# A change to a kernel

A Trainium2 kernel in raw Bass. Each change is traced through the code before it is run; then its result is given, and at the end why.

## The inputs

From the reference program:

~~~python
D_MODEL = 1024
BATCH = 1
SEQ = 256
DEPTH = 2
HEAD_DIM = 64
MIX_WIDTH = D_MODEL
N_HEADS_A = (MIX_WIDTH // 2) // (2 * HEAD_DIM)
DV_A = 2 * HEAD_DIM
N_HEADS_B = (MIX_WIDTH // 2) // HEAD_DIM
DILATED_PATTERNS = ((128, 1), (512, 4), (2048, 16))
N_HEADS_C = (MIX_WIDTH // 2) // HEAD_DIM
MOBA_BLOCK = 256
MOBA_TOPK = 3
MOBA_Q_CHUNK = 16
N_HEADS_D = (MIX_WIDTH // 2) // HEAD_DIM
FORGET_BIAS_INIT = 4.0
Q_BLOCK = 128
NUM_BUCKETS = 32
MAX_DISTANCE = 128
N_BIAS_HEADS = max(N_HEADS_A + N_HEADS_B, N_HEADS_C)
D_FF = -(-8 * D_MODEL // (3 * 256)) * 256
LN_EPS = 1e-5
DEEPNORM_ALPHA = (2 * DEPTH) ** 0.25
DEEPNORM_BETA = (8 * DEPTH) ** -0.25
ATTN_SCALE = HEAD_DIM ** -0.5
AB_SIZES = [N_HEADS_A * 2 * HEAD_DIM, N_HEADS_A * 2 * HEAD_DIM, N_HEADS_A * DV_A,
            N_HEADS_B * HEAD_DIM, N_HEADS_B * HEAD_DIM, N_HEADS_B * HEAD_DIM]
CD_SIZES = [N_HEADS_C * HEAD_DIM] * 3 + [N_HEADS_D * HEAD_DIM] * 3 + [N_HEADS_D]
IN_AB = sum(AB_SIZES)
NA_KH = 8
def setup_inputs(seed=0):
    out = dict(first_inputs(seed))
    for name, value in second_inputs(seed + 1).items():
        if name != "x":
            out[name + "_2"] = value
    return out
def setup_inputs(seed=0):
    import zlib
    import numpy as np
    out = dict(_drawn_inputs(seed))
    spreads = {}
    factors = {'b_ada': 3.955,
     'diff_subln_g': 8.0,
     'forget_b': 32.056,
     'b_ada_2': 2.797,
     'norm_g_2': 8.0,
     'qk_norm_g_2': 8.0,
     'na_rpb_2': 8.0,
     'wa_sink_2': 8.0}
    for name, (base, spread) in spreads.items():
        noise = np.random.default_rng([zlib.crc32(name.encode()), seed]).standard_normal(out[name].shape)
        drawn = base * np.exp(spread * noise) if base else spread * noise
        out[name] = jnp.asarray(drawn.astype(out[name].dtype))
    for name, factor in factors.items():
        out[name] = (out[name] * factor).astype(out[name].dtype)
    return out
~~~

## The kernel

This version passes the check below. Parts that the changes do not touch are left out, as marked.

~~~python
from contextlib import ExitStack
import numpy as np
import concourse.bass as bass
from concourse import mybir
F32 = mybir.dt.float32
F32R = mybir.dt.float32r
ALU = mybir.AluOpType
ACT = mybir.ActivationFunctionType
AX = mybir.AxisListType
P = 128
D = 1024
NT = D // P
T = 256
DFF = 2816
NF = DFF // P
DEPTH = 2
HD = 64
CW = 256
KC = 8
PIECE = 2
SPLIT = 4
# ... lines 22 to 31 left out
AK = KC * CW // AW
AG = KC // AK
# ... lines 34 to 49 left out
    for kv in range(2):
# ... lines 51 to 87 left out
    def __init__(self, sem, credit=0):
        self.sem, self.total, self.credit = sem, credit, credit
    def take(self, n):
        at = self.total
        self.total += n
        return at
class At:
    def __init__(self, reg, u, unroll, n):
        self.reg, self.u, self.unroll, self.n = reg, u, unroll, n
    def __call__(self, f):
        first = f(self.u)
        if self.reg is None:
            return first
        steps = [f(self.u + self.unroll * k) for k in range(self.n)]
        by = steps[1] - steps[0]
        assert all(b - a == by for a, b in zip(steps, steps[1:])), steps
        return self.reg * by + first if by else first
def each(eng, lo, hi, unroll, body, chain=None, links=0):
    for s in range(lo, hi):
        body(At(None, s, 1, 1))
class Chain:
    def __init__(self, eng, sem):
        self.eng, self.sem, self.k, self.reg, self.per = eng, sem, 0, None, 0
# ... lines 111 to 119 left out
    def wait(self, k):
        self.eng.wait_ge(self.sem, self.reg * self.per + k if self.reg is not None else k)
    def link(self, ins):
        self.wait(self.mark(ins))
class Chunk:
    def __init__(self, n, kind, weight, k0, kt, c0, cw, order):
        self.n, self.kind, self.weight = n, kind, weight
        self.k0, self.kt, self.c0, self.cw, self.order = k0, kt, c0, cw, order
        self.pieces = []
class Piece:
    def __init__(self, g, chunk, k0, kt):
        self.g, self.chunk, self.k0, self.kt = g, chunk, k0, kt
class Stage:
    def __init__(self, kind, *, ada=None, bias=None, bias_in=None, chunks=None, diff=None,
                 first=None, gain=None, gain_b=None, gate=None, groups=None, h_wait=None, half=None, hidden=None,
                 hi=None, host=None, items=None, koff=None, ktile=None, last_ln=None, layer=None, hosted=None,
# ... lines 136 to 142 stand in the diff
        self.hi, self.host, self.items, self.koff, self.ktile = hi, host, items, koff, ktile
        self.last_ln, self.layer, self.hosted, self.mm, self.n = last_ln, layer, hosted, mm, n
        self.name, self.nblk, self.need, self.normed, self.o_wait, self.out = name, nblk, need, normed, o_wait, out
        self.pairs, self.q_in, self.qoff, self.qtile, self.ready = pairs, q_in, qoff, qtile, ready
        self.rmm, self.ro, self.root, self.rows, self.sums, self.scale = rmm, ro, root, rows, sums, scale
# ... lines 148 to 154 stand in the diff
class Item:
    def __init__(self, what, chunk, grp, host, n):
        self.what, self.chunk, self.grp, self.host, self.n = what, chunk, grp, host, n
class Rows:
    def __init__(self, chunks, host, grp):
        self.chunks, self.host, self.grp = chunks, host, grp
class Half:
    def __init__(self, n, p, qt, nb, q, k, qoff, koff, vblk, vcol, vw, vrow, bias, sink, diff, out):
        self.n, self.p, self.qt, self.nb, self.q, self.k = n, p, qt, nb, q, k
        self.qoff, self.koff, self.vblk, self.vcol, self.vw, self.vrow = qoff, koff, vblk, vcol, vw, vrow
# ... lines 165 to 167 left out
class Step:
    def __init__(self, g, u, host, gg, ug):
        self.g, self.u, self.host, self.gg, self.ug = g, u, host, gg, ug
# ... lines 171 to 174 left out
def _build(nc, ctx, a, c, out):
# ... lines 176 to 180 left out
    HH = sb("H_hi", [P, NT, 2 * T], F32R)
    HL = sb("H_lo", [P, NT, 2 * T], F32R)
    RAWS = sb("raw_weights", [P, RAW, KC * CW])
    WH = sb("weight_hi", [P, SPLIT, PIECE * CW], F32R)
    WL = sb("weight_lo", [P, SPLIT, PIECE * CW], F32R)
# ... lines 186 to 222 left out
    AH = region("hidden_hi", [P, NF, 2 * T], F32R)
    AL = region("hidden_lo", [P, NF, 2 * T], F32R)
# ... lines 225 to 264 left out
    BANK = [ctx.enter_context(nc.psum_tensor(f"bank{b}", [P, 512], F32)) for b in range(8)]
    PAIR = [(BANK[0], BANK[1]), (BANK[2], BANK[3])]
# ... lines 267 to 273 left out
    lo_done = (sem("lo_done_even"), sem("lo_done_odd"))
# ... lines 275 to 295 left out
    qn_sq, qn_sums, qn_root = Tally(sem("qknorm_sq")), Tally(sem("qknorm_sums")), Tally(sem("qknorm_root"))
# ... lines 297 to 301 left out
    second = Tally(sem("second_map_scaled"))
# ... lines 303 to 309 left out
    CHUNKS, PIECES, GROUPS, ADA = [], [], [], []
# ... lines 311 to 314 left out
    def chunk(kind, w, k0, kt, c0, cw=CW, order=None):
        ch = Chunk(len(CHUNKS), kind, w, k0, kt, c0, cw, order)
# ... lines 317 to 332 left out
    ADA_CHUNKS = [24, 24, 36, 36]
    def vectors(ch):
        m, at = ch.order
        return 1 if m < 2 or (m == 3 and at * AW >= 5 * D) else 2
    def ada_chunk():
        m, k = ada_at["m"], ada_at["c"]
        ch = chunk("a", view(W["ada"][m]), AK * (k % AG), AK, AW * (k // AG), AW, order=(m, k // AG))
        ADA.append(ch)
        ada_at["c"] += 1
        if ada_at["c"] == ADA_CHUNKS[m]:
            ada_at.update(m=m + 1, c=0)
        return ch
    PLAN = []
# ... lines 346 to 362 left out
    def item_tiles(it):
        kind = it.what[0]
        return [12] if kind == "kv" else [(0 if kind == "q" else 8) + it.what[1] + j for j in range(2)] \
            if kind in "qk" else []
    def add(kind, **k):
        now = dict(h_wait=h_ready.total, o_wait=o_done.total, x=x_ready.total,
                   bias_in=bias_in.total, last_ln=False)
        PLAN.append(Stage(kind, **{**now, **k}))
        return PLAN[-1]
    def ada_run(n):
        add("ada", chunks=[ada_chunk() for _ in range(n)], hosted=len(ADA))
    def need(ada, last):
        n = sum(ADA_CHUNKS[:ada]) + D // CW * (last + 1)
        assert n <= len(ADA), (n, len(ADA))
        return n // AG
    def mod(kind, ada, shift, scale, n, gain=None, gain_b=None, last_ln=False):
        s = add(kind, ada=ada, shift=shift, scale=scale, n=n, gain=gain, gain_b=gain_b, last_ln=last_ln,
                need=None if last_ln else need(ada, max(shift, scale)))
        if kind != "mod":
# ... lines 382 to 384 left out
            if kind == "ln":
                s.mean, s.cen = mean_mm.take(1), centred.take(8)
        if kind == "ln":
            s.x_out = x_ready.take(1)
        if not last_ln:
            s.src = mod_src.take(8) if kind != "mod" else None
            s.hi, s.t2, s.h = (t.take(8) for t in (mod_hi, mod_t2, h_ready))
    def ffn(w_in, w_out, n, ada, gate, half, hosted, first):
# ... lines 393 to 399 stand in the diff
        add("ffn_in", hosted=done, n=n, steps=steps, silu=silu_g.take(11), a32=act32.take(11), hi=act_hi.take(11),
            ready=act_ready.take(11), host=host)
# ... lines 402 to 408 stand in the diff
            need=need(ada, gate))
    def w_out(w, n, ada, gate, first, hosted):
        groups = [Rows(chunks=[chunk("g", view(w), 0, KC, CW * m)], host=ada_chunk() if m < hosted else None,
                       grp=group("dve")) for m in range(4)]
        all_hosted = len(ADA) if ada == 3 else None
        add("proj", hosted=all_hosted, n=n, groups=groups, ada=ada, gate=gate, half=False, hidden=False, first=first,
            ready=o_done.total, x_out=x_ready.take(1),
            need=need(ada, gate))
    def qkv(w, items, n, hosted, q_n, layer):
        st = add("qkv", n=n, items=[], ready=h_ready.total, first=n == T, layer=layer)
        for c0, what in items:
            if what[0] == "forget":
# ... lines 421 to 427 stand in the diff
        if layer >= 2:
            st.sq, st.sums, st.root, st.rstd = qn_sq.take(13), qn_sums.take(13), qn_root.take(4), qn_rstd.take(4)
            st.rows = {t: q_n if t < 8 else n for t in range(13)}
            st.mm, st.take = {}, {}
            for at in sorted(QK_AT):
                for what in QK_AT[at]:
                    if what[0] in ("spread", "rope", "dup"):
                        st.mm[what], st.take[what] = qn_mm.take(1), qn_read.take(1)
            st.bias_in = bias_in.total + 16 * 34
        st.hosted = len(ADA)
        state.update(q_in=st.done, normed=None, hosted=st.hosted)
    def heads(qtile, ktile, vcol, out, bias, sink=None, diff=False, nblk=lambda qt: 4, qoff=0, koff=0, vblk=0,
              vrow=640, vw=P):
        return [Half(n=0, p=p, qt=qt, nb=nblk(qt), q=qtile(p), k=ktile(p), qoff=qoff, koff=koff, vblk=vblk,
                     vcol=vcol(p), vw=vw, vrow=vrow, bias=bias and (lambda hh, p=p, qt=qt: bias(p, hh, qt)),
                     sink=None if sink is None else sink(p), diff=diff, out=out(p))
                for p in range(4) for qt in range(2)]
    def attention(halves, sub=None):
        s = add("attn", halves=halves, sub=sub, **state)
        s.bias_in = bias_in.total
        for n, h in enumerate(halves):
# ... lines 449 to 451 left out
            h.sk = sink_done.take(2) if h.sink is not None else None
            h.pb = probs.take(h.units)
            h.second = second.take(1) if h.diff else None
            h.pv = pv_done.take(1)
            h.o = o_done.take(1) if h.qt else o_done.total
        for n, h in enumerate(halves):
            h.tu, h.cp = turned.take(h.slots), copied.take(h.slots)
            if sub and n == sub[1]:
                s.sub_cp = copied.take(2)
        at = 0
# ... lines 462 to 464 left out
    def causal_heads(q, k, vcol, out_tile, bias, diff=False):
# ... lines 466 to 490 left out
    add("bias", what="t5", rows=(12, 8), take=bias_in.take(16 * 9))
    attention(causal_heads(0, 0, 0, 0, t5(lambda p, hh: 2 * p + hh))
              + causal_heads(4, 4, 512, 4, lambda p, hh, qt: CAUSAL[:, T - P * (qt + 1):T]))
    FORGET = PLAN[-1].halves[8:]
    w_out(a["w_o"][1], T, 1, 2, True, 3)
    mod("ln", 1, 3, 4, T, gain=16, gain_b=48)
    ffn(a["w_ffn_in"][1], a["w_ffn_out"][1], T, 1, 5, False, True, True)
    mod("ln", 1, 0, 0, T, gain=24, gain_b=56, last_ln=True)
    for l in range(DEPTH):
        last = l == DEPTH - 1
        n = 2 * T
        mod("rms", 2 + l, 0, 1, n, gain=64 + 24 * l)
        ffn(a["w_ffn_up_2"][l, 0], a["w_ffn_down_2"][l, 0], n, 2 + l, 2, True, True, False)
        mod("rms", 2 + l, 3, 4, n, gain=64 + 24 * l + 8)
        qkv(a["w_in_2"][l],
            [(1024, ("k", 0)), (2048, ("kv",)), (1280, ("k", 2)), (512, ("q", 4)), (768, ("q", 6)), (0, ("q", 0)),
             (256, ("q", 2)), (1536, ("v", 0)), (1792, ("v", 256))], n, 2 if last else 5, T if last else n, 2 + l)
        add("bias", what="na", layer=l, take=bias_in.take(16 * 34))
        state["normed"] = qn_read.total
        halves = heads(lambda p: p, lambda p: p, lambda p: P * p, lambda p: p,
                       lambda p, hh, qt: BT[:, 512 * (2 * p + hh) + T * qt:512 * (2 * p + hh) + T * qt + T])
        halves += heads(lambda p: 4 + p, lambda p: 5 + p // 2, lambda p: 512 + HD * (p // 2), lambda p: 4 + p,
                        lambda p, hh, qt: WINDOW[:, qt, :], sink=lambda p: 8 * l + 2 * p, vw=HD)
        if not last:
            one = dict(nblk=lambda qt: 2, qoff=T, koff=T, vblk=2, bias=None)
            halves += heads(lambda p: p, lambda p: p, lambda p: P * p, lambda p: p, **one)
            halves += heads(lambda p: 4 + p, lambda p: 5 + p // 2, lambda p: 512 + HD * (p // 2), lambda p: 4 + p,
                            sink=lambda p: 8 * l + 2 * p, vw=HD, **one)
        attention(halves)
        n2 = T if last else 2 * T
        w_out(a["w_out_2"][l], n2, 2 + l, 5, False, 4)
        mod("rms", 2 + l, 6, 7, n2, gain=64 + 24 * l + 16)
# ... lines 523 to 528 stand in the diff
        eng.wait_ge(landed[f(at.u).n % RAW], at(lambda s: 16 * (f(s).n // RAW + 1)))
    def wait_split(eng, at, f):
        eng.wait_ge(lo_done[f(at.u).g % 2], at(lambda s: f(s).g // 2 + 1))
    def split_low(eng, at, f):
        p = f(at.u)
        ch = p.chunk
# ... lines 535 to 539 left out
    def ahead(at, f, split, late):
        p = f(at.u)
        if p.g + SPLIT >= len(PIECES):
            return
        if PIECES[p.g + SPLIT].chunk.n - p.chunk.n > RAW:
            late.append(p.g + SPLIT)
        else:
            split(at, lambda s: PIECES[f(s).g + SPLIT])
    def wait_slot(eng, at, f):
        if f(at.u).n < RAW:
            return
        before = lambda s: CHUNKS[f(s).n - RAW]
        if before(at.u).kind == "g":
            wait_split(eng, at, lambda s: before(s).pieces[-2])
            if at.reg is not None:
                eng.sem_inc(sp_waited, 1)
            wait_split(eng, at, lambda s: before(s).pieces[-1])
        else:
            eng.wait_ge(ada_used, at(lambda s: before(s).raw_order + 1))
        if at.reg is not None:
            eng.sem_inc(sp_waited, 1)
    def unroll(s):
        return 4 if s.host else 2
# ... lines 563 to 568 left out
    def _(sp):
        def load(at, f):
            ch = f(at.u)
            wait_slot(sp, at, f)
            src = ch.weight[:, ch.k0:ch.k0 + ch.kt, bass.ds(at(lambda s: f(s).c0), ch.cw)]
            sp.dma_start(raw_ap(ch.n, ch.kt, ch.cw), src).then_inc(landed[ch.n % RAW], 16)
        def load_one(ch):
            load(At(None, 0, 1, 1), lambda s: ch)
# ... lines 577 to 585 stand in the diff
            step(At(None, 10, 1, 1))
        def bias(s, part, parts):
            if part == 0:
                sp.wait_ge(skew_out, 48)
                sp.wait_ge(region_free, 1)
                sp.wait_ge(h_ready.sem, s.h_wait)
                if s.what == "na":
                    sp.wait_ge(na_out, 16)
            if s.what == "t5":
                h0, n = s.rows
                tiles = [(CAUSAL[:, :], c["neg_causal"])]
                for r in range(0, P, T5_COPIES):
                    src = bass.AP(t5_dram.tensor, h0 * BIAS_L + P - 1 - r,
                                  [[N_T5 * BIAS_L - 1, T5_COPIES], [BIAS_L, n], [1, T]])
                    tiles.append((BT[r:r + T5_COPIES, 0:n * T].rearrange("p (h k) -> p h k", h=n), src))
            else:
                tiles, row = [], NA_ROWS * NA_WIDTH
                for q in range(4):
                    half, qt = q % 2, q // 2
                    for h in range(NA_H):
                        src = bass.AP(na_dram.tensor, (s.layer * NA_H + h) * row + (3 - q) * NA_WIDTH + 63,
                                      [[NA_LINE - 1, 64], [NA_WIDTH, 4], [1, 64]])
                        dst = BT[64 * half:64 * half + 64, 512 * h + T * qt:512 * h + T * qt + T]
                        tiles.append((dst.rearrange("p (i k) -> p i k", i=4), src))
                if part == 0:
# ... lines 611 to 614 left out
            for dst, src in tiles[len(tiles) * part // parts:len(tiles) * (part + 1) // parts]:
                sp.dma_start(dst, src).then_inc(bias_in.sem, 16)
        for s, after in zip(PLAN, PLAN[1:] + [None]):
            if s.kind == "ada":
                for ch in s.chunks:
# ... lines 620 to 641 left out
    def _(pool):
# ... lines 643 to 680 left out
        def ffn_in(s):
            def step(at):
                t = at(lambda k: 2 * k)
                pool.wait_ge(act_hi.sem, at(lambda k: s.hi + k + 1))
                pool.tensor_tensor(AL[:, bass.ds(t, 2), 0:s.n], T2[:, :, 0:s.n],
                                   AH[:, bass.ds(t, 2), 0:s.n].bitcast(F32), ALU.subtract
                                   ).then_inc(act_ready.sem, 1)
            each(pool, 0, 10, unroll(s), step)
            step(At(None, 10, 1, 1))
        for s in PLAN:
# ... lines 691 to 701 left out
            elif s.kind == "attn":
                if s.sub:
# ... lines 704 to 707 left out
    def _(pe):
        closed, one = {"at": 0}, At(None, 0, 1, 1)
        def mm(o, w, x, start, stop):
            return pe.matmul(o, w, x, start=start, stop=stop, skip_group_check=True)
        def product(o, kt, wh, wl, xh, xl, start, stop):
            mm(o, wh, xh, start, False)
            mm(o, wh, xl, False, False)
            return mm(o, wl, xh, False, stop)
        def ada(at, f):
            close(f(at.u).raw_order)
# ... lines 718 to 721 left out
        def sum_rows(g):
            nv = vectors(ADA[AG * g])
# ... lines 724 to 728 left out
                    ins = mm(B_ADA[:, j * nv + v:j * nv + v + 1],
                             ACC[:, g % 2, v, j * P:(j + 1) * P], ones[:, 0:1], True, True)
            ins.then_inc(ada_sum, 1)
        def wait_bank(at, f):
            g = f(at.u)
# ... lines 734 to 742 stand in the diff
                for k in range(pc.kt):
                    kk = k_base + pc.k0 + k
                    if ready:
                        ready(kk)
                    for j in range(width):
                        ins = product(PAIR[grp.n % 2][j][:, 0:n], kk, wh[:, k, j * P:(j + 1) * P],
                                      wl[:, k, j * P:(j + 1) * P], xh[:, kk, 0:n], xl[:, kk, 0:n],
                                      kk == 0, kk == kt_all - 1)
                    if left:
                        ins = left(wh, wl, k, kk)
                ins.then_inc(piece_used.sem, 1)
                if hook:
                    hook(i)
        def tokens(ch, grp, n, col, cw, bank_of, at_col):
            def part(wh, wl, k, kk):
                for tt in range(n // P):
                    o = bank_of(tt)[:, at_col(tt):at_col(tt) + cw]
                    first = kk == 0 and at_col(tt) == 0
                    h, lo = HH[:, kk, tt * P:(tt + 1) * P], HL[:, kk, tt * P:(tt + 1) * P]
                    mm(o, h, wh[:, k, col:col + cw], first, False)
                    mm(o, h, wl[:, k, col:col + cw], False, False)
                    ins = mm(o, lo, wh[:, k, col:col + cw], False, kk == KC - 1)
                return ins
            return part
        def modulated(last):
            return lambda kk: pe.wait_ge(h_ready.sem, last - NT + kk + 1)
        def qk_norm(s, i, j):
            for what in QK_AT.get((i, j), ()):
                kind, t = what
                if kind == "sums":
                    if t:
                        pe.wait_ge(qn_root.sem, s.root + t)
                    for k, tile in enumerate(ROUNDS[t]):
                        pe.wait_ge(qn_sq.sem, s.sq + ROUND_END[t] - len(ROUNDS[t]) + k + 1)
# ... lines 777 to 779 left out
                elif kind in ("spread", "rope", "dup"):
                    pe.wait_ge(qn_read.sem, s.take[what] - 1)
                    o = B_T[s.take[what] % 2]
                    if kind == "spread":
                        (r, k), w = place(t), s.rows[t]
                        pe.wait_ge(spread_in, 16 * 5 * (s.layer - 1))
# ... lines 786 to 788 left out
                    elif kind == "rope":
                        pe.wait_ge(qn_read.sem, s.take["spread", t] + 1)
                        ins = mm(o[:, 0:T], rotate[:, :], qk_tile(t)[:, 0:T], True, True)
                    else:
                        pe.wait_ge(qn_read.sem, s.take["rope", 12] + 1)
                        ins = mm(o[:, :], dup[t][:, :], KB[:, 4, :], True, True)
                    ins.then_inc(qn_mm.sem, 1)
# ... lines 796 to 802 stand in the diff
                    for k in range(KC):
                        ins = product(B_STAT[0:8, 0:T], k, FH[:, k, :], FL[:, k, :], HH[:, k, 0:T], HL[:, k, 0:T],
# ... lines 805 to 833 stand in the diff
        def proj(s, norm):
            xh, xl, kt = (AH, AL, NF) if s.hidden else (HH, HL, NT)
            if not s.hidden:
                pe.wait_ge(o_done.sem, s.ready)
            def hidden(kk):
                if kk % 2 == 0:
                    pe.wait_ge(act_ready.sem, s.ready - NF // 2 + kk // 2 + 1)
            def two(at):
                for b in range(2):
                    grp = lambda k: s.groups[2 * k + b]
                    wait_bank(at, lambda k: grp(k).grp)
                    for j in range(len(grp(0).chunks)):
                        features(at, lambda k: grp(k).chunks[j], grp(at.u).grp, kt, KC * j, xh, xl, s.n,
                                 ready=hidden if s.hidden and at.u == 0 and b == 0 else None)
                    if grp(at.u).host:
                        ada(at, lambda k: grp(k).host)
                    if b or at.u:
                        sums(norm, 2 * at.u + b - 1, s.groups[2 * at.u + b - 1].grp.done)
            for k in range(2):
                two(At(None, k, 1, 1))
            if s.hosted:
                close(s.hosted)
        def setup():
# ... lines 857 to 866 left out
            for i, b in enumerate(TURN_BANKS):
# ... lines 868 to 902 left out
        def attn(s):
# ... lines 904 to 961 left out
            pe.wait_ge(ada_out, s.hosted // AG)
# ... lines 963 to 981 left out
        for before, s, after in zip([None] + PLAN, PLAN, PLAN[1:] + [None]):
# ... lines 983 to 1001 left out
    def _(act):
        chain = Chain(act, act_chain)
        late = list(range(SPLIT))
        one = At(None, 0, 1, 1)
        def split(at, f):
            p = f(at.u)
            ch = p.chunk
            wait_landed(act, at, lambda s: f(s).chunk)
# ... lines 1010 to 1055 left out
        def squares(s, m, done):
            if s.kind == "rms":
# ... lines 1058 to 1060 left out
        def stats(s, before):
            act.wait_ge(x_ready.sem, s.x)
            for t in range(6 if s.kind == "rms" and before.kind == "proj" else 0, NT):
                if s.kind == "ln":
# ... lines 1065 to 1067 left out
            bank, eps = (B_T[0], EPS[:, 0:1]) if s.kind == "ln" else (B_STAT, EPS[:, 1:2])
            act.activation(RB[:, 0:s.n], bank[:, 0:s.n], ACT.Sqrt, bias=eps, scale=1.0 / D).then_inc(rstd_sq.sem, 1)
        def modulate(s):
            act.wait_ge(ada_out, s.need)
            ad = AD[s.ada]
            def tile(at):
                par, t = at.u % 2, at(lambda k: k)
                if s.kind != "mod":
                    act.wait_ge(mod_src.sem, at(lambda k: s.src + k + 1))
                wait_apart(act, h_ready.sem, at(lambda k: s.h + k - 1), act_waited)
                for v in range(s.n // T):
                    cols = slice(v * T, v * T + T)
                    src = T1[:, par, cols] if s.kind == "rms" else \
                        X[:, bass.ds(t, 1), cols].rearrange("p o n -> p (o n)")
                    sc = GS[:, bass.ds(t, 1), v] if s.kind == "rms" else ad[:, bass.ds(at(lambda k: 8 * s.scale + k), 1), v]
# ... lines 1083 to 1088 stand in the diff
            for j, t in enumerate(item_tiles(it)):
                (r, k), w = place(t), s.rows[t]
                if r:
                    act.wait_ge(qn_sums.sem, s.sums + ROUND_END[r - 1])
                act.activation(SQUARES[k][:, 0:w], pair[j][:, 0:w], ACT.Square).then_inc(qn_sq.sem, 1)
        def qk_roots(s, i, j):
# ... lines 1095 to 1101 left out
                                   ).then_inc(qn_root.sem, 1)
        def qkv(s):
            if s.layer == 0:
                act.wait_ge(skew_out, 48)
            for i, it in enumerate(s.items):
# ... lines 1107 to 1113 stand in the diff
                used(one, lambda _: it.chunk.pieces[-1])
                pair, kind, n = PAIR[it.grp.n % 2], it.what[0], it.n
                if kind in "qk":
                    dst, t = (QB if kind == "q" else KB), it.what[1]
                    for j in range(2):
                        ins = act.activation(dst[:, t + j, 0:n], pair[j][:, 0:n], ACT.Copy,
                                             scale=-SCALE if s.first and kind == "q" else 1.0)
                elif kind == "v":
                    row = D if s.first else 640
                    v = VB[:, 0:n // P * row].rearrange("p (b n) -> p b n", n=row)
                    for j in range(n // T):
                        ins = act.activation(v[:, 2 * j:2 * j + 2, it.what[1]:it.what[1] + CW],
                                             pair[j][:, :].rearrange("p (b n) -> p b n", b=2), ACT.Copy)
                else:
                    v = VB[:, :].rearrange("p (b n) -> p b n", n=640)
                    act.activation(KB[:, 4, :], pair[0][:, :], ACT.Copy)
                    ins = act.activation(v[:, :, 512:640], pair[1][:, :].rearrange("p (b n) -> p b n", b=4),
                                         ACT.Copy)
                if s.layer >= 2:
                    qk_squares(s, it)
                ins.then_inc(ev_act.sem, 1)
        def ffn_in(s):
            n = s.n
            def hidden_hi(at):
                t = at(lambda k: 2 * k)
                wait_apart(act, act32.sem, at(lambda k: s.a32 + k + 1), act_waited)
# ... lines 1140 to 1146 stand in the diff
                act.activation(T1[:, 0, 0:n], PAIR[gg.n % 2][0][:, 0:n], ACT.Silu)
# ... lines 1148 to 1154 stand in the diff
            step(At(None, 10, 1, 1))
        def proj(s, norm):
            for m, g in enumerate(s.groups):
                for ch in g.chunks:
                    for p in ch.pieces:
                        ahead(one, lambda _: p, split, late)
                    if m and ch is g.chunks[0]:
                        squares(norm, m - 1, s.groups[m - 1].grp.done)
# ... lines 1163 to 1168 left out
        def attn(s):
            hs = s.halves
            def exp(h):
                first = 2 * (h.n % 2)
                act.wait_ge(nmax.sem, h.mx + 1)
                if h.sink is not None:
# ... lines 1175 to 1178 left out
                for hh in range(2) if h.sink is not None else ():
                    act.activation(ES[:, first + hh:first + hh + 1], SINK[:, h.sink + hh:h.sink + hh + 1], ACT.Exp,
                                   bias=NM[:, first + hh:first + hh + 1]).then_inc(sink_done.sem, 1)
                for hh in range(2):
                    j, nk = first + hh, P * h.nb
# ... lines 1184 to 1219 left out
        for before, s, after in zip([None] + PLAN, PLAN, PLAN[1:] + [None]):
# ... lines 1221 to 1242 left out
    def _(dve):
        chain = Chain(dve, dve_chain)
        late = list(range(SPLIT))
        closed = {"read": 0, "acc": [0, 0]}
        one = At(None, 0, 1, 1)
        def split(at, f):
            split_low(dve, at, f)
        def flush():
            while late:
                g = late.pop(0)
                split(one, lambda _: PIECES[g])
        def used(at, f):
            dve.wait_ge(piece_used.sem, at(lambda s: f(s).g + SPLIT + 1))
        def ada(at, f, part=0, parts=1):
            ch = f(at.u)
            g, first = ch.raw_order // AG, ch.raw_order % AG * AK
            if part == 0:
                if first and g > closed["read"]:
                    close(ch.raw_order)
                wait_landed(dve, at, f)
                if first == 0 and g >= 2:
                    dve.wait_ge(ada_sum, g - 1)
            w, nv = raw_ap(ch.n, AK, AW), vectors(ch)
            for k in range(AK * part // parts, AK * (part + 1) // parts):
                for v in range(nv):
                    acc = ACC[:, g % 2, v, :]
                    i = first + k if ch.order[0] < 2 else 8 + 2 * (first + k) + v
                    if first + k == 0:
                        ins = dve.tensor_scalar(acc, w[:, k, :], SILU_C[:, i:i + 1], None, ALU.mult)
                    else:
                        chain.wait(closed["acc"][v])
                        ins = dve.scalar_tensor_tensor(out=acc, in0=w[:, k, :], scalar=SILU_C[:, i:i + 1], in1=acc,
                                                       op0=ALU.mult, op1=ALU.add)
                    closed["acc"][v] = chain.mark(ins)
# ... lines 1277 to 1282 stand in the diff
                ahead(at, lambda k: f(k).pieces[i], split, late)
                if host:
                    ada(at, host, i, n)
                if hook:
                    hook(i)
# ... lines 1288 to 1291 left out
        def columns(g):
            m, at = ADA[AG * g].order
            nv, n = vectors(ADA[AG * g]), AW // P
# ... lines 1295 to 1345 left out
        def norm(s):
            n, ad = s.n, AD[s.ada]
            rms = s.kind == "rms"
# ... lines 1349 to 1352 left out
            if s.kind == "ln":
# ... lines 1354 to 1358 left out
            if s.kind != "mod":
                dve.wait_ge(rstd_sq.sem, s.rstd + 1)
                chain.link(dve.reciprocal(RB[:, 0:n], RB[:, 0:n]))
            linked = s.kind == "ln"
            def tile(at):
                par, t = at.u % 2, at(lambda k: k)
                x = flat(X[:, bass.ds(t, 1), 0:n])
                if s.kind != "mod":
# ... lines 1367 to 1369 left out
                    if rms:
# ... lines 1371 to 1379 left out
                    dve.wait_ge(mod_src.sem, at(lambda k: s.src + k + 1))
                for v in range(n // T):
                    cols = slice(v * T, v * T + T)
                    src = T1[:, par, cols] if rms else flat(X[:, bass.ds(t, 1), cols])
                    sc = GS[:, bass.ds(t, 1), v] if rms else ad[:, bass.ds(at(lambda k: 8 * s.scale + k), 1), v]
# ... lines 1385 to 1398 stand in the diff
                pair = PAIR[s.steps[at.u].ug.n % 2]
                for j in range(2):
                    ins = dve.tensor_tensor(T2[:, j, 0:n], T1[:, j, 0:n], pair[j][:, 0:n], ALU.mult)
                ins.then_inc(act32.sem, 1)
                dve.wait_ge(act32.sem, at(lambda k: s.a32 + k + 1))
                dve.sem_inc(ev_dve.sem, 1)
            each(dve, 0, 11, 2, step)
            if s.hosted:
                close(s.hosted)
        def proj(s):
            n, ad = s.n, AD[s.ada]
            dve.wait_ge(ada_out, s.need)
            for m, g in enumerate(s.groups):
                for ch in g.chunks:
                    ahead_of(one, lambda _: ch, (lambda _: g.host) if g.host and ch is g.chunks[-1] else None)
                used(one, lambda _: g.chunks[-1].pieces[-1])
                pair = PAIR[g.grp.n % 2]
# ... lines 1416 to 1418 left out
                if s.first:
                    for j in range(2):
                        t = 2 * m + j
                        ins = dve.tensor_scalar(T2[:, j, 0:n], pair[j][:, 0:n], ad[:, 8 * s.gate + t, :], None, ALU.mult)
# ... lines 1423 to 1425 left out
                else:
                    for j in range(2):
                        t = 2 * m + j
                        for v in range(n // T):
                            cols = slice(v * T, v * T + T)
                            gate = GS[:, t, v:v + 1] if s.half else ad[:, 8 * s.gate + t, v:v + 1]
                            ins = dve.scalar_tensor_tensor(out=X[:, t, cols], in0=pair[j][:, cols], scalar=gate,
                                                           in1=X[:, t, cols], op0=ALU.mult, op1=ALU.add)
                chain.link(ins)
                dve.sem_inc(g.grp.tally.sem, 1)
# ... lines 1436 to 1461 left out
        def qk_norm(s, i, j):
            for what in QK_AT.get((i, j), ()):
# ... lines 1464 to 1474 left out
                elif kind != "sums":
                    o = B_T[s.take[what] % 2]
                    dve.wait_ge(qn_mm.sem, s.mm[what] + 1)
# ... lines 1478 to 1490 left out
        def attn(s):
            dve.wait_ge(bias_in.sem, s.bias_in)
            hs = s.halves
            def maxima(h):
                first, nk = 2 * (h.n % 2), P * h.nb
# ... lines 1496 to 1520 left out
            def row_scale(h):
                both = slice(2 * (h.n % 2), 2 * (h.n % 2) + 2)
# ... lines 1523 to 1527 left out
                first, nk = 2 * (h.n % 2), P * h.nb
                if h.diff:
                    p1 = PR[:, first + 1, 0:nk]
                    dve.tensor_scalar(p1, p1, RI[:, first + 1:first + 2], LAM[:, 4:5], ALU.mult, ALU.mult
                                      ).then_inc(second.sem, 1)
# ... lines 1533 to 1537 left out
            def join(h):
                first, nk = 2 * (h.n % 2), P * h.nb
                dve.wait_ge(second.sem, h.second + 1)
                dve.scalar_tensor_tensor(out=PR[:, first, 0:nk], in0=PR[:, first, 0:nk], scalar=RI[:, first:first + 1],
                                         in1=PR[:, first + 1, 0:nk], op0=ALU.mult, op1=ALU.add).then_inc(probs.sem, 1)
            def take(h, pair):
# ... lines 1544 to 1547 left out
                else:
                    hi, lo = HH[:, h.out, h.qoff:h.qoff + T], HL[:, h.out, h.qoff:h.qoff + T]
# ... lines 1550 to 1553 left out
            for i, h in enumerate(hs):
# ... lines 1555 to 1561 left out
                if s.sub and i == s.sub[2]:
                    sub_norm()
            take(hs[-1], (len(hs) - 1) // 2)
        for s in PLAN:
            if s.kind == "setup":
                setup()
            elif s.kind == "ada":
                for ch in s.chunks:
                    ada(one, lambda _, ch=ch: ch)
                    if ch is s.chunks[3]:
                        lambdas()
                close(s.hosted)
                flush()
            elif s.kind in ("mod", "ln", "rms"):
                if s.need:
                    dve.wait_ge(ada_out, s.need)
                norm(s)
            elif s.kind == "qkv":
                for i, it in enumerate(s.items):
# ... lines 1581 to 1586 stand in the diff
                    close(s.hosted)
            elif s.kind == "ffn_in":
                ffn_in(s)
            elif s.kind == "proj":
                proj(s)
            elif s.kind == "attn":
                attn(s)
            elif s.kind == "finish":
# ... lines 1595 to 1600 left out
def kernel(**inputs):
# ... lines 1602 to 1609 left out
    for name, v in shape_constants().items():
# ... lines 1611 to 1617 left out
~~~

## The check

Each version is built for the chip and then run in the instruction-level simulator with its race detector on. The run must end, and the outputs must be finite and agree with the reference within bounds. A version can fail by a data race, a semaphore race, a deadlock, NaN or inf, wrong values, a read of memory that it has not written, or a refusal by the build. The simulator fills memory that was never written with NaN and refuses most reads of bytes that still belong to an earlier tile. The race detector takes semaphore waits and drains, with what follows from them, as order. Queue order serves between TensorE's matmuls and transposes, except in the row-tile case below; on another engine it does not order a compute instruction's write after an earlier compute instruction's read, whatever the distance. It also counts as data races, when nothing orders them, two engines on one PSUM bank and 32-partition quadrant, reads included; two matmuls from different row tiles of one tiling mode into one bank and quadrant; and two Pool instructions in which different Q7 cores both read or both write the same 16 partitions, the cores being counted from each operand's start partition. A wait on an engine's compute instruction covers its earlier compute instructions. Most reads of SBUF or PSUM bytes last written under another tensor's name are refused, padding included.

## Change 1, to the kernel above

~~~diff
--- before.py
+++ after.py
@@ -136,7 +136,7 @@
                  mm=None, n=None, name=None, nblk=None, need=None, normed=None, o_wait=None, out=None, pairs=None,
                  q_in=None, qoff=None, qtile=None, ready=None, rmm=None, ro=None, root=None, rows=None, sums=None, scale=None,
                  shift=None, silu=None, sink=None, sq=None, steps=None, take=None, unroll=None, vblk=None,
-                 vcol=None, vrow=None, vw=None, what=None, x=None, x_out=None, a32=None, halves=None, sub=None):
+                 vcol=None, vrow=None, vw=None, what=None, lead=None, x=None, x_out=None, a32=None, halves=None, sub=None):
         self.kind, self.ada, self.bias, self.bias_in = kind, ada, bias, bias_in
         self.chunks, self.diff, self.first, self.gain, self.gain_b = chunks, diff, first, gain, gain_b
         self.gate, self.groups, self.h_wait, self.half, self.hidden = gate, groups, h_wait, half, hidden
@@ -148,7 +148,7 @@
         self.shift, self.silu, self.sink, self.sq, self.steps = shift, silu, sink, sq, steps
         self.take, self.unroll, self.vblk, self.vcol, self.vrow = take, unroll, vblk, vcol, vrow
         self.vw, self.what, self.x, self.x_out, self.a32 = vw, what, x, x_out, a32
-        self.halves, self.sub = halves, sub
+        self.halves, self.sub, self.lead = halves, sub, lead
 class Group:
     def __init__(self, n, tally, done):
         self.n, self.tally, self.done = n, tally, done
@@ -393,7 +393,7 @@
         steps, host = [], hosted
         for s in range(NF // 2):
             g = chunk("g", view(w_in), 0, KC, CW * s)
-            a1 = ada_chunk() if host and len(ADA) < sum(ADA_CHUNKS) else None
+            a1 = ada_chunk() if s and host and len(ADA) < sum(ADA_CHUNKS) else None
             u = chunk("g", view(w_in), 0, KC, DFF + CW * s)
             steps.append(Step(g=g, u=u, host=a1, gg=group("act"), ug=group("dve")))
         done = len(ADA) if steps[-1].host is None and host else None
@@ -402,7 +402,7 @@
         groups = []
         for m in range(4):
             cs = [chunk("g", view(w_out), k, min(KC, NF - k), CW * m) for k in range(0, NF, KC)]
-            groups.append(Rows(chunks=cs, host=ada_chunk() if steps[-1].host and m < 3 else None,
+            groups.append(Rows(chunks=cs, host=ada_chunk() if steps[-1].host else None,
                                grp=group("dve")))
         add("proj", n=n, groups=groups, ada=ada, gate=gate, half=half, hidden=True, first=first,
             ready=act_ready.total, x_out=x_ready.take(1),
@@ -421,7 +421,7 @@
                 st.items.append(Item(what=what, chunk=None, grp=None, host=None, n=n))
             else:
                 ch = chunk("g", view(w), 0, KC, c0)
-                host = ada_chunk() if len(st.items) < hosted else None
+                host = ada_chunk() if 0 < len(st.items) <= hosted else None
                 st.items.append(Item(what=what, chunk=ch, grp=group("act"), host=host,
                                      n=q_n if what[0] == "q" else n))
         st.done = ev_act.total
@@ -523,6 +523,17 @@
         ffn(a["w_ffn_up_2"][l, 1], a["w_ffn_down_2"][l, 1], n2, 2 + l, 8, True, True, False)
     add("finish")
     assert len(ADA) == sum(ADA_CHUNKS), len(ADA)
+    for s, after in zip(PLAN, PLAN[1:]):
+        if after.kind in ("ffn_in", "qkv") and s.kind in ("mod", "ln", "rms"):
+            s.lead = (after.steps[0].g, after.steps[0].u) if after.kind == "ffn_in" else \
+                (after.items[0].chunk, after.items[1].chunk)
+            at = s.lead[0].pieces[0].g
+            PIECES[at:at + 8] = [c.pieces[i] for i in range(4) for c in s.lead]
+    for k, p in enumerate(PIECES):
+        p.g = k
+    def lead_split(s, t, split_next):
+        if s.lead and t >= 3 and t < 7:
+            split_next(s.lead[t % 2 ^ 1].pieces[(t - 3) // 2])
     def raw_ap(n, kt, cw):
         return RAWS[:, n % RAW, 0:kt * cw].rearrange("p (t n) -> p t n", t=kt)
     def wait_landed(eng, at, f):
@@ -577,9 +588,12 @@
         def ffn_in(s):
             def step(at):
                 load(at, lambda k: s.steps[k].g)
+                if at.u == 0:
+                    load(at, lambda k: s.steps[k].u)
                 if s.steps[at.u].host:
                     load(at, lambda k: s.steps[k].host)
-                load(at, lambda k: s.steps[k].u)
+                if at.u:
+                    load(at, lambda k: s.steps[k].u)
             step(At(None, 0, 1, 1))
             step(At(None, 1, 1, 1))
             each(sp, 2, 10, unroll(s), step)
@@ -734,9 +748,11 @@
             if g.n >= 2:
                 before = lambda s: GROUPS[f(s).n - 2]
                 pe.wait_ge(before(at.u).tally.sem, at(lambda s: before(s).done))
-        def features(at, f, grp, kt_all, k_base, xh, xl, n, width=2, left=None, ready=None, hook=None):
+        def features(at, f, grp, kt_all, k_base, xh, xl, n, width=2, left=None, ready=None, hook=None, only=None):
             ch = f(at.u)
             for i, pc in enumerate(ch.pieces):
+                if only is not None and i != only:
+                    continue
                 wait_split(pe, at, lambda s: f(s).pieces[i])
                 wh = WH[:, pc.g % SPLIT, :].rearrange("p (t n) -> p t n", n=CW)
                 wl = WL[:, pc.g % SPLIT, :].rearrange("p (t n) -> p t n", n=CW)
@@ -796,7 +812,6 @@
         def qkv(s):
             for i, it in enumerate(s.items):
                 ch, grp = it.chunk, it.grp
-                ready = modulated(s.ready) if it is s.items[0] else None
                 hook = (lambda j: qk_norm(s, i, j)) if s.layer >= 2 else None
                 if it.what[0] == "forget":
                     pe.wait_ge(fg_lo, 1)
@@ -805,29 +820,49 @@
                                       k == 0, k == KC - 1)
                     ins.then_inc(fg_mm, 1)
                     continue
+                pair = PAIR[grp.n % 2]
+                if i < 2:
+                    wait_bank(one, lambda _: grp)
+                    if i == 0:
+                        continue
+                    both = s.items[0:2]
+                    for k in range(KC // PIECE):
+                        for m, b in enumerate(both):
+                            part = tokens(b.chunk, b.grp, s.n, P, P, lambda tt: PAIR[b.grp.n % 2][1], lambda tt: P * tt) \
+                                if b.what[0] == "kv" else None
+                            features(one, lambda _: b.chunk, b.grp, KC, 0, HH, HL, b.n, 1 if part else 2, part,
+                                     ready=modulated(s.ready) if m == 0 else None, only=k)
+                    if it.host:
+                        ada(one, lambda _: it.host)
+                    continue
                 wait_bank(one, lambda _: grp)
-                pair = PAIR[grp.n % 2]
                 if it.what[0] == "v":
                     part = tokens(ch, grp, s.n, 0, CW, lambda tt: pair[tt // 2], lambda tt: CW * (tt % 2))
                     features(one, lambda _: ch, grp, KC, 0, HH, HL, s.n, 0, part, hook=hook)
-                elif it.what[0] == "kv":
-                    part = tokens(ch, grp, s.n, P, P, lambda tt: pair[1], lambda tt: P * tt)
-                    features(one, lambda _: ch, grp, KC, 0, HH, HL, s.n, 1, part, ready=ready, hook=hook)
                 else:
-                    features(one, lambda _: ch, grp, KC, 0, HH, HL, it.n, ready=ready, hook=hook)
+                    features(one, lambda _: ch, grp, KC, 0, HH, HL, it.n, hook=hook)
                 if it.host:
                     ada(one, lambda _: it.host)
             if s.hosted:
                 close(s.hosted)
         def ffn_in(s):
-            def step(at, ready=None):
+            def first(at, ready):
+                st = s.steps[at.u]
                 wait_bank(at, lambda k: s.steps[k].gg)
-                features(at, lambda k: s.steps[k].g, s.steps[at.u].gg, KC, 0, HH, HL, s.n, ready=ready)
+                wait_bank(at, lambda k: s.steps[k].ug)
+                for k in range(KC // PIECE):
+                    features(at, lambda k: s.steps[k].g, st.gg, KC, 0, HH, HL, s.n, ready=ready, only=k)
+                    features(at, lambda k: s.steps[k].u, st.ug, KC, 0, HH, HL, s.n, only=k)
+                if st.host:
+                    ada(at, lambda k: s.steps[k].host)
+            def step(at):
+                wait_bank(at, lambda k: s.steps[k].gg)
+                features(at, lambda k: s.steps[k].g, s.steps[at.u].gg, KC, 0, HH, HL, s.n)
                 if s.steps[at.u].host:
                     ada(at, lambda k: s.steps[k].host)
                 wait_bank(at, lambda k: s.steps[k].ug)
                 features(at, lambda k: s.steps[k].u, s.steps[at.u].ug, KC, 0, HH, HL, s.n)
-            step(At(None, 0, 1, 1), modulated(s.h_wait))
+            first(At(None, 0, 1, 1), modulated(s.h_wait))
             each(pe, 1, 11, unroll(s), step)
             if s.hosted:
                 close(s.hosted)
@@ -1083,6 +1118,7 @@
                     sh = ad[:, bass.ds(at(lambda k: 8 * s.shift + k), 1), v]
                     ins = act.activation(T2[:, par, cols], src, ACT.Identity, bias=sh, scale=sc)
                 ins.then_inc(mod_t2.sem, 1)
+                lead_split(s, t, lambda p: ahead(one, lambda _: p, split, late))
             each(act, 0, 8, 2, tile)
         def qk_squares(s, it):
             pair = PAIR[it.grp.n % 2]
@@ -1107,7 +1143,10 @@
                 if it.what[0] == "forget":
                     forget_logs()
                     continue
-                for j, p in enumerate(it.chunk.pieces):
+                if i == 0:
+                    for p in [b.chunk.pieces[j] for j in (2, 3) for b in s.items[0:2]]:
+                        ahead(one, lambda _: p, split, late)
+                for j, p in enumerate(it.chunk.pieces) if i > 1 else ():
                     ahead(one, lambda _: p, split, late)
                     if s.layer >= 2:
                         qk_roots(s, i, j)
@@ -1140,7 +1179,11 @@
                 act.activation(AH[:, bass.ds(t, 2), 0:n], T2[:, :, 0:n], ACT.Copy).then_inc(act_hi.sem, 1)
             def step(at):
                 gg = s.steps[at.u].gg
-                for i in range(KC // PIECE):
+                if at.u == 0:
+                    for i in (2, 3):
+                        ahead(at, lambda k: s.steps[k].g.pieces[i], split, late)
+                        ahead(at, lambda k: s.steps[k].u.pieces[i], split, late)
+                for i in range(KC // PIECE) if at.u else ():
                     ahead(at, lambda k: s.steps[k].g.pieces[i], split, late)
                 used(at, lambda k: s.steps[k].g.pieces[-1])
                 act.wait_ge(act32.sem, at(lambda k: s.a32 + k))
@@ -1148,7 +1191,7 @@
                 act.activation(T1[:, 1, 0:n], PAIR[gg.n % 2][1][:, 0:n], ACT.Silu).then_inc(silu_g.sem, 1)
                 act.wait_ge(silu_g.sem, at(lambda k: s.silu + k + 1))
                 act.sem_inc(ev_act.sem, 1)
-                for i in range(KC // PIECE):
+                for i in range(KC // PIECE) if at.u else ():
                     ahead(at, lambda k: s.steps[k].u.pieces[i], split, late)
                 hidden_hi(at)
             each(act, 0, 10, unroll(s), step)
@@ -1277,6 +1320,12 @@
             if part == parts - 1:
                 chain.wait(closed["acc"][nv - 1])
                 dve.sem_inc(ada_used, 1)
+        def lead_rest(first, second, host):
+            for i in (2, 3):
+                for ch in (first, second):
+                    ahead(one, lambda _: ch.pieces[i], split, late)
+                    if host:
+                        ada(one, lambda _: host, 2 * i - 4 + (ch is second), 4)
         def ahead_of(at, f, host=None, hook=None):
             n = len(f(at.u).pieces)
             for i in range(n):
@@ -1385,14 +1434,18 @@
                     sh = ad[:, bass.ds(at(lambda k: 8 * s.shift + k), 1), v]
                     ins = dve.tensor_scalar(flat(HH[:, bass.ds(t, 1), cols]), src, sc, sh, ALU.mult, ALU.add)
                 ins.then_inc(mod_hi.sem, 1)
+                lead_split(s, t, lambda p: ahead(one, lambda _: p, split, late))
             each(dve, 0, 8, 2, tile, chain if linked else None, 2)
             if s.kind == "ln":
                 dve.drain().then_inc(x_ready.sem, 1)
         def ffn_in(s):
             n = s.n
             def step(at):
-                ahead_of(at, lambda k: s.steps[k].g, (lambda k: s.steps[k].host) if s.steps[at.u].host else None)
-                ahead_of(at, lambda k: s.steps[k].u)
+                if at.u == 0:
+                    lead_rest(s.steps[0].g, s.steps[0].u, s.steps[0].host)
+                else:
+                    ahead_of(at, lambda k: s.steps[k].g, (lambda k: s.steps[k].host) if s.steps[at.u].host else None)
+                    ahead_of(at, lambda k: s.steps[k].u)
                 used(at, lambda k: s.steps[k].u.pieces[-1])
                 dve.wait_ge(silu_g.sem, at(lambda k: s.silu + k + 1))
                 dve.wait_ge(act_ready.sem, at(lambda k: s.ready + k))
@@ -1581,6 +1634,10 @@
                     if it.what[0] == "forget":
                         forget_cum()
                         continue
+                    if i == 1:
+                        lead_rest(s.items[0].chunk, it.chunk, it.host)
+                    if i < 2:
+                        continue
                     ahead_of(one, lambda _: it.chunk, (lambda _: it.host) if it.host else None,
                              (lambda j: qk_norm(s, i, j)) if s.layer >= 2 else None)
                 if s.hosted:
~~~

### Trace

1. The hunks in order.
 - `Stage` gains a field `lead`, default None, stored.
 - `ffn`: step 0 has no ADA host, and `u` directly follows `g` in chunk numbers.
 - `ffn` output projection: all four groups may host, where three did.
 - `qkv` plan: hosts move from items 0..hosted-1 to items 1..hosted.
 - After planning: the eight pieces of the first two chunks are interleaved in `PIECES`, every `p.g` is renumbered, and `lead_split` is added.
 - SP `ffn_in`: step 0 loads `g`, then `u`.
 - PE `features`: `only` selects one piece.
 - PE `qkv` and `ffn_in`: the first two chunks run piece by piece in turn, on both PSUM pairs.
 - ACT and DVE modulate tiles call `lead_split`.
 - ACT `qkv`/`ffn_in` and DVE `lead_rest`: the remaining lookahead splits, with the hosted ADA work in quarters.

2. Host counts. An FFN had 11 + 3 = 14 hosts and now has 10 + 4 = 14. A second-half `qkv` has nine items with hosted 5 or 2, so items 1..5 or 1..2 carry the same count. Could a later hosting starve a `need`? Working back from a total of 120, taking the last `w_out` as ending at 117 (it closes `len(ADA)` when `ada == 3`; the last FFN hosts the other three): second-half layer 1 starts at 97, layer 0 at 60, the T FFN at 46. T FFN's `need(1, 5)` is 48 chunks, 46 before it and two hosted at its own steps 1 and 2. Layer 0's first mod needs 56; chunk 55 is hosted at step 10 of the T FFN. The next projection needs 60; chunk 59 now sits in group 3 of the preceding projection, still a whole stage early. Layer 1's last mod needs 116, met by its `w_out`. No wait ends up ahead of its producer. The `qkv` calls of the first two layers are in omitted lines, so their hosted counts cannot be formed.

3. Piece numbering. With lead start `at`, the slice assignment gives g0,u0,g1,u1,g2,u2,g3,u3 at `at`..`at+7`. Both chunks have KC/PIECE = 4 pieces, and no host chunk stands between them in `PIECES`. `p.g` is rewritten for all pieces before any engine body runs. PE issues `for k` then g, u, each ending in `piece_used` plus one: the same order, so `wait_split` and `used` keep their counts.

4. Who makes each split? `ahead(p)` splits `PIECES[p.g+4]`. The last four pieces of the preceding projection produce g0,u0,g1,u1; for the first `qkv`, `flush()` makes them from `late = list(range(SPLIT))`. `lead_split`: `t % 2 ^ 1` parses as `(t % 2) ^ 1`. t=3 gives lead[0].pieces[0], target g2; t=4 lead[1].pieces[0], target u2; t=5 target g3; t=6 target u3. Then ACT's `(2, 3)` loops and DVE's `lead_rest` take g2,u2,g3,u3, with targets `at+8`..`at+11`. Each target appears once, ascending, on both engines. No gap.

5. Can the split inside the modulate loop wait for its own output? g2 takes g0's slot, so at t=3 ACT and DVE need PE to finish g0. g0 covers kk 0 and 1, thus h_ready tiles 0 and 1, whose `mod_hi` and `mod_t2` were incremented at t=0 and 1. t=4 needs u0, same tiles. t=5 needs g1, tiles 2 and 3; t=6 needs u1. PE's `wait_bank` on both groups asks for evacuations of groups n-2, from the preceding stage. DVE's split waits for ACT's high half; ACT's tile t needs only `mod_src` of tile t, already issued by DVE before its own split. No cycle.

6. Slot reuse. `wait_slot` checks `pieces[-2]` and `pieces[-1]`, which formerly lay on two parities. Now all g pieces are even relative to `at` and all u pieces odd. `wait_split(pieces[-1])` asks `lo_done[parity] >= g//2 + 1`; the whole chunk lies on that parity and splits ascend, so the last count covers all four. Freeing stays sound.

7. Raw ring. Projection end: last chunk L, new host L+1, g L+2, u L+3. While splitting u0, DVE has not finished host L+1, so the slot must belong to a chunk at most L. For RAW >= 3, L+3-RAW <= L, fully split by then; a larger distance goes to `late` through `> RAW`. In `qkv`, chunks c, c+1, host c+2, item 2 at c+3: distance 3 again. The passing plan already has distance 3 between projection groups with a host. RAW itself is omitted.

8. SP order. `ffn_in` loads g, u for step 0, then g, host, u from step 1: chunk-number order. For `qkv` the load loop is omitted. Question: does a bias part run between items 0 and 1? `bias` part 0 waits `h_ready` at the full mod count, while tile 4 now needs item 1 landed; such placement would deadlock. The printed lines do not place it there, so this stays open.

9. PSUM and operands. `gg` and `ug`, or items 0 and 1, are consecutive groups, hence different PAIRs and four different banks. The Trainium skill's PSUM page says a first matmul clears bits only in its own bank and quadrants, so interleaving two groups across banks does not reset either. The token part of kv keeps its start rule in `pair[1]`, which `width` 1 leaves free. No two engines meet there: ACT waits `used(pieces[-1])`, DVE likewise.

10. Removed hooks. `qk_norm` and `qk_roots` no longer run for i < 2, on PE, ACT and DVE alike. If `QK_AT` had keys with i of 0 or 1, increments would be missing. Item 1's squares are taken only after its evacuation, so a round holding kv can be summed from item 2. `QK_AT` is omitted; nothing printed shows such a key.

11. `lead_rest` runs ADA parts 2i-4 and 2i-3: 0,1,2,3 of 4, complete, with `ada_used` incremented at part 3. PE's `ada` follows the pair, and items 0 and step 0 have no host to lose. Lambdas over loop variables are called within their own iteration.

12. Weighing. The riskiest new access is the write of g2 into g0's weight slot during modulation; `piece_used`, met by PE from tiles 0 and 1, orders it. What remains open, the SP bias placement and the `QK_AT` keys, is unseen, and either would hang. The printed lines are consistent, so the forecast is a pass, with deadlock as the next candidate.

Verdict before the run: it passes the check (chance of passing: 72 in 100).

### Result

The version failed with a data race.

~~~text
PsumBankConflict: PSUM bank conflict (core 0): PE WRITE(bank0) and the earlier Activation READ(bank0) both use PSUM bank 0, partitions 0-31, and nothing orders them: the earlier instruction is Activation instruction #928 and engine PE is only synchronized with Activation instructions through #927.
Prior Instruction I-21057 : ACT Activation out=[dt.float32@tmp1_set:[[1024, 128], [1, 512]]] in=[dt.float32@bank0_set:[[512, 128], [1, 512]], 0, 1, 0] func=ActivationFunctionType.Square  update:S[qknorm_sq]++1
Current Instruction I-9931 :  PE Matmult wait:S[lo_done_even]>=267 out=[dt.float32@bank0_set:[[512, 128], [1, 512]]] in=[dt.float32r@H_hi_set:[[4096, 128], [1, 512]], dt.float32r@weight_hi_set:[[2048, 128], [1, 128]]] start_tensor_calc=True stop_tensor_calc=False tile_size=(128, 128) tile_position=(0, 0) 
~~~

## Trying a fix

The message sets PE's write of `bank0`, waiting `lo_done_even` >= 267, against Activation #928, the `Square` updating `qknorm_sq`; PE is covered through #927 only. In ACT's `qkv`, `ins.then_inc(ev_act.sem, 1)` sits on the last copy, ahead of the squares, so `wait_bank` does not cover them. Formerly ACT split item 2's pieces in item 1's loop, after item 0's squares, and PE's split wait carried that order. Now the `if i == 0:` loop makes all four of item 2's splits before item 0's evacuation. PE must therefore wait for item 0's two squares before item 2. Item 3's splits still follow item 1's squares. A wait on `qn_sq` leaves ACT's order alone; putting squares before copies would weaken what `qn_sq` covers.

~~~diff
--- before.py
+++ after.py
@@ -837,4 +837,6 @@
                     continue
                 wait_bank(one, lambda _: grp)
+                if i == 2 and s.layer >= 2:
+                    pe.wait_ge(qn_sq.sem, s.sq + len(item_tiles(s.items[0].what and s.items[0])))
                 if it.what[0] == "v":
                     part = tokens(ch, grp, s.n, 0, CW, lambda tt: pair[tt // 2], lambda tt: CW * (tt % 2))
~~~

Item 0 holds tiles 8 and 9, so the first two increments after `s.sq` are its squares, and PE's wait covers both before item 2 writes the pair. These squares likely belong to the first round and wait for no sums, so no cycle arises. No count or buffer changes. Left-out `QK_AT` keys or another order formerly carried by item 2's late splits could still fail. Chance of passing: 80 in 100.

The patched version passed the check.

The pass confirms that ordering item 2 after item 0's squares is enough for this check; the patched version was not run on a chip. The patch cures the fault: the overlap that it forbids, of these squares with item 2's matmuls into the same pair, is the one reported. That PE's split wait carried the order rests on left-out waits. `s.items[0].what and s.items[0]` is just `s.items[0]`. All the squares still lie outside `ev_act`; from item 1 on, the split order still guards them, through the same left-out waits.

## Why change 1 failed

The deciding rule is that a wait on an engine's compute instruction covers that instruction and the engine's earlier compute instructions, not later ones. In ACT `qkv`, `ins` is assigned by the copies and `qk_squares(s, it)` reads `pair[j]` after them, so a freeing count carried by `ins` leaves those reads out. Before the change they were protected by the split order, through DVE's low split, which presumably needs ACT's high half.

A chip can be harmed. The Trainium skill's PSUM page says TensorE writing while ScalarE reads one bank and quadrant raises `PSUM_COLLISION` and corrupts reads. An early write could also spoil the norm sums.

The trace in hindsight. Step 9 went wrong: "No two engines meet there: ACT waits `used(pieces[-1])`, DVE likewise." That wait orders ACT's reads after the matmuls that fill the pair. It says nothing of the next matmuls into the same pair, and `wait_bank` closes that direction only for the reads up to `ins`.

Step 4 checked that each split is made once, in ascending order, but not which ACT reads used to precede it. Comparing the new `if i == 0` loop with the former per-item loop would have shown the move.

Step 10 mentioned the squares only for when sums could start. The open points in steps 8 and 10 stand in the patched version too and did not stop it from passing. Step 12's "The printed lines are consistent" was false: the printed ACT `qkv` and `wait_bank` lines leave these squares outside the freeing count, and the new `if i == 0:` loop takes away the split order that had stood in for it. Step 5's "ACT's tile t needs only `mod_src` of tile t" was also false, since the printed `wait_apart(act, h_ready.sem, at(lambda k: s.h + k - 1), act_waited)` asks for earlier tiles of `h_ready` too; that did not decide the run.

To carry over. When a change moves lookahead work to before an evacuation, list every read of the PSUM pair and see which instruction carries the freeing increment. A read issued after that instruction may have been ordered only by the moved work.
